# A change to a kernel

A Trainium2 kernel in Tile. Each change is traced through the code before it is run; then its result is given, and at the end why.

## The inputs

From the reference program:

~~~python
D_MODEL = 1024
BATCH = 1
SEQ = 512
DEPTH = 1
CHUNK = 64
EPS = 1e-6
A_HEADS = 8
A_DK = 128
A_DV = 256
CONV_W = 4
B_HEADS = 4
B_DK = 256
B_DV = 512
ROPE_BASE = 10000.0
D_FF = 4 * D_MODEL
A_QK = A_HEADS * A_DK
A_V = A_HEADS * A_DV
B_QK = B_HEADS * B_DK
B_V = B_HEADS * B_DV
IN_SIZES = (A_QK, A_QK, A_V, A_V, A_HEADS, A_HEADS, B_QK, B_QK, B_V, B_V, D_MODEL, D_MODEL)
D_IN = sum(IN_SIZES)
kernel_name = "hybrid_gdn_retention_sandwich_block"
_drawn_inputs = setup_inputs
def setup_inputs(seed: int = 0) -> dict:
    key = jax.random.key(seed)
    ks = jax.random.split(key, 16)
    L = DEPTH
    def nrm(k, shape, fan_in):
        return jax.random.normal(k, shape, jnp.float32) * fan_in ** -0.5
    def gain(k, shape):
        return 1.0 + 0.05 * jax.random.normal(k, shape, jnp.float32)
    x = jax.random.normal(ks[0], (BATCH, SEQ, D_MODEL), jnp.float32)
    dt = jnp.exp(jax.random.uniform(ks[8], (L, A_HEADS), jnp.float32,
                                    minval=math.log(1e-3), maxval=math.log(1e-1)))
    dt_bias = dt + jnp.log(-jnp.expm1(-dt))
    a_log = jnp.log(jax.random.uniform(ks[9], (L, A_HEADS), jnp.float32, minval=1.0, maxval=16.0))
    return {
        "x": x,
        "norm_mix_pre": gain(ks[1], (L, D_MODEL)),
        "norm_mix_post": gain(ks[2], (L, D_MODEL)),
        "norm_mlp_pre": gain(ks[3], (L, D_MODEL)),
        "norm_mlp_post": gain(ks[4], (L, D_MODEL)),
        "w_in": nrm(ks[5], (L, D_MODEL, D_IN), D_MODEL),
        "conv_a": nrm(ks[6], (L, CONV_W, 2 * A_QK + A_V), CONV_W),
        "a_log": a_log,
        "dt_bias": dt_bias,
        "norm_a": gain(ks[7], (L, A_DV)),
        "norm_b": gain(ks[10], (L, B_V)),
        "w_br_a": nrm(ks[11], (L, A_V, D_MODEL), A_V),
        "w_br_b": nrm(ks[12], (L, B_V, D_MODEL), B_V),
        "w_out": nrm(ks[13], (L, D_MODEL, D_MODEL), D_MODEL),
        "w_up": nrm(ks[14], (L, D_MODEL, D_FF), D_MODEL),
        "w_down": nrm(ks[15], (L, D_FF, D_MODEL), D_FF),
    }
def setup_inputs(seed=0):
    import zlib
    import numpy as np
    out = dict(_drawn_inputs(seed))
    spreads = {}
    factors = {}
    for name, (base, spread) in spreads.items():
        noise = np.random.default_rng([zlib.crc32(name.encode()), seed]).standard_normal(out[name].shape)
        drawn = base * np.exp(spread * noise) if base else spread * noise
        out[name] = __import__('jax').numpy.asarray(drawn.astype(out[name].dtype))
    for name, factor in factors.items():
        out[name] = (out[name] * factor).astype(out[name].dtype)
    return out
~~~

## The kernel

This version passes the check below. Parts that the changes do not touch are left out, as marked.

~~~python
import itertools
from contextlib import ExitStack
import numpy as np
import concourse.bass as bass
import concourse.tile as tile
from concourse import mybir
from concourse._compat import with_exitstack
F32 = mybir.dt.float32
F32R = mybir.dt.float32r
I32 = mybir.dt.int32
BF16 = mybir.dt.bfloat16
AF = mybir.ActivationFunctionType
ALU = mybir.AluOpType
PSUM = bass.MemoryType.PSUM
DRAM = bass.MemoryType.DRAM
P = 128
T = 512
D = 1024
EPS = 1e-6
OFF_QA, OFF_KA, OFF_VA, OFF_ZA = 0, 1024, 2048, 4096
# ... lines 21 to 26 stand in the diff
def shape_constants():
    j = np.arange(P)
    ident = np.eye(P, dtype=np.float32)
    tri = (j[:, None] <= j[None, :]).astype(np.float32)
    c_mat = np.concatenate([ident, tri], axis=1)
    inv_freq = np.float32(10000.0) ** (-np.arange(0, 256, 2, dtype=np.float32) / np.float32(256))
    ang = np.arange(T, dtype=np.float32)[:, None] * inv_freq[None, :].astype(np.float32)
    rope = np.stack([np.cos(ang).T, np.sin(ang).T], axis=1).astype(np.float32)
    s = np.arange(P)[:, None]
    t = np.arange(T)[None, :]
    same = (s // 64) == (t // 64)
    past = (s // 64) < (t // 64)
    dist = np.where(same, np.abs(t - s), t - s).astype(np.float64)
    dec = []
    for h in range(4):
        lg = np.float64(np.log1p(-np.exp2(np.float32(-5.0 - h))).astype(np.float32))
        dec.append(np.where(same | past, np.exp(lg * np.maximum(dist, 0)), 0.0) / 16.0)
    decay = np.stack(dec).astype(np.float32)
    return {
        "c_mat": np.ascontiguousarray(c_mat),
        "c_rope": np.ascontiguousarray(rope),
        "c_decay": np.ascontiguousarray(decay),
    }
@with_exitstack
def hybrid_block_kernel(ctx: ExitStack, tc: tile.TileContext, a: dict, out: bass.AP):
    nc = tc.nc
    x_d = a["x"][0]
    w_in = a["w_in"][0]
    w_br = [a["w_br_a"][0], a["w_br_b"][0]]
    w_out, w_up, w_down = a["w_out"][0], a["w_up"][0], a["w_down"][0]
    cp = ctx.enter_context(tc.tile_pool(name="cp", bufs=1))
# ... lines 58 to 65 stand in the diff
    sm = ctx.enter_context(tc.tile_pool(name="sm", bufs=2))
    psm = ctx.enter_context(tc.tile_pool(name="psm", bufs=4, space=PSUM))
    psx = ctx.enter_context(tc.tile_pool(name="psx", bufs=4, space=PSUM))
    dr = ctx.enter_context(tc.tile_pool(name="dr", bufs=2, space=DRAM))
    def mm3(ps, lhs, rhs, first, last):
        lh, ll = lhs
        rh, rl = rhs
        nc.tensor.matmul(ps, lh, rh, start=first, stop=False)
        nc.tensor.matmul(ps, lh, rl, start=False, stop=False)
        nc.tensor.matmul(ps, ll, rh, start=False, stop=last)
    def weights(src, k0, nk, c0, ncols, keep=None, paced=True):
        n = nk * ncols
        i = next(loads)
        pool, tag = raw_pools[i % len(raw_pools)]
        raw = pool.tile([P, 1024], F32, tag=tag, name="raw", bufs=2)
        load = nc.sync.dma_start(
# ... lines 82 to 97 stand in the diff
            lo = ring.tile([P, 1024], F32R, tag="wlo", name="wlo")
        else:
            hi, lo = keep
        with tc.high_priority(ahead):
            nc.scalar.copy(hi[:, :n], raw[:, :n])
            nc.vector.tensor_tensor(lo[:, :n], raw[:, :n], hi[:, :n], ALU.subtract)
        return (
            hi[:, :n].rearrange("p (k c) -> p k c", k=nk),
            lo[:, :n].rearrange("p (k c) -> p k c", k=nk),
        )
    class BlockSums:
        def __init__(self, src, c1, c2, tag):
            def block(kh, c):
# ... lines 111 to 140 stand in the diff
        (a22, a11), a21, a12 = full
        for a, (kh, th) in ((a21, (0, 1)), (a22, (1, 1)), (a11, (0, 0)), (a12, (1, 0))):
            h, l = quarter(xs, kh, th)
            nc.vector.tensor_tensor(a, h, l, ALU.add)
        nc.vector.tensor_tensor(a22, a21, a22, ALU.subtract)
        nc.vector.tensor_tensor(a21, a11, a21, ALU.subtract)
        nc.vector.tensor_tensor(a11, a22, a11, ALU.subtract)
        nc.vector.tensor_tensor(a12, a12, a11, ALU.add)
        for i, a in enumerate((a22, a11, a21, a12)):
            s = form(i)
            nc.scalar.copy(s[:, 0], a)
            nc.vector.tensor_tensor(s[:, 1], a, s[:, 0], ALU.subtract)
            quarters[f"s{i + 1}"] = [s[:, 0], s[:, 1]]
    def bank(pool):
        if pool is psx:
            return [psx.tile([P, T], F32, tag="dl", name="dl", bufs=3) for _ in range(2)]
        return [psm.tile([P, T], F32, tag="mm", name="mm") for _ in range(2)]
    def block_products(src, sums, product):
        def plain(pss, x, kh, c, first):
            for ks in range(2):
                product(pss, x, ks, weights(src, 4 * kh + 2 * ks, 2, c, 512, paced=False), first)
        def summed(pss, x, i, first):
            for ks in range(2):
                product(pss, x, ks, sums.weights(i, ks), first)
        return plain, summed
    def seven(src, c1, c2, sums, product, temp, out):
        plain, summed = block_products(src, sums, product)
# ... lines 168 to 170 left out
        with tc.high_priority(400):
            for t in range(2):
                nc.scalar.copy(p1[t], a[t])
# ... lines 174 to 192 left out
    def token_product(quarters):
        pinned = []
        def product(pss, x, ks, wts, first):
            wh, wl = wts
            xh, xl = quarters[x]
            for t in range(2):
                tt = slice(t * P, (t + 1) * P)
                for kk in range(2):
                    k = 2 * ks + kk
                    lhs, rhs = (xh[:, k, tt], xl[:, k, tt]), (wh[:, kk, :], wl[:, kk, :])
                    for i in range(3):
# ... lines 204 to 207 left out
                        if pinned:
                            tc.keep_in_program_order(m)
                        pinned.append(m)
        return product
    def feature_major(src, xs, c0, ncols, kts, krow0=0):
# ... lines 213 to 215 left out
        for k0 in range(0, kts, step):
            wh, wl = weights(src, krow0 + k0, step, c0, ncols)
# ... lines 218 to 229 left out
    def token_major(src, lhs, c0, kts, krow0=0):
        pss = [psm.tile([P, T], F32, tag="mm", name="mm") for _ in range(4)]
        for k0 in range(0, kts, 2):
            wh, wl = weights(src, krow0 + k0, 2, c0, 512)
# ... lines 234 to 268 left out
    def transpose(ps, src):
        nc.tensor.transpose(ps, src, ident)
# ... lines 271 to 276 left out
    def root(v, pin=lambda ins: ins):
# ... lines 278 to 286 left out
    def rows_to_features(xn, t, dst):
        tt = slice(t * P, (t + 1) * P)
        for half in range(2):
# ... lines 290 to 294 left out
            nc.scalar.copy(dst[0][:, ks, tt], ps)
            nc.vector.tensor_tensor(dst[1][:, ks, tt], ps, dst[0][:, ks, tt], ALU.subtract)
# ... lines 297 to 322 left out
    with tc.tile_pool(name="xp", bufs=2) as xp:
# ... lines 324 to 332 left out
        def keep_warm(n):
            for _ in range(n):
                tc.keep_in_program_order(nc.tensor.matmul(pw, warm[:, 0:P], warm, start=True, stop=True))
        k_acc = cp.tile([P, 4, D], F32R, tag="acc", name="keep")
        kept = [(k_acc[:, 2 * i, :], k_acc[:, 2 * i + 1, :]) for i in range(2)]
        for _ in range(2):
            w = act.tile([P, 2, D], F32R, tag="og", name="keep")
            kept.append((w[:, 0, :], w[:, 1, :]))
        xts, raws = [], []
        for pair in range(2):
            for t in (2 * pair, 2 * pair + 1):
                xt = xp.tile([P, D], F32, tag="x", name="x", bufs=4)
                nc.sync.dma_start(xt, x_d[t * P : (t + 1) * P, :])
                xts.append(xt)
            for j in (2 * pair, 2 * pair + 1):
                raw = xp.tile([P, 1024], F32, tag="kraw", name="kraw", bufs=4)
                nc.sync.dma_start(
                    raw.rearrange("p (k c) -> p k c", k=2),
                    w_in[2 * j * P : (2 * j + 2) * P, OFF_KA : OFF_KA + 512].rearrange("(k p) c -> p k c", p=P),
                )
                raws.append(raw)
                next(loads)
        pin = tc.keep_in_program_order
# ... lines 356 to 361 left out
        def squares(t):
            v = xp.tile([P, 1], F32, tag="xv", name="xv")
            junk = xp.tile([P, D], BF16, tag="junk", name="junk")
            pin(nc.scalar.activation(junk, xts[t], AF.Square, accum_out=v))
            return v
        def rstd(v, into=None):
            pin(nc.vector.tensor_scalar(v, v, 1.0 / D, EPS, ALU.mult, ALU.add))
            return root(v, (lambda ins: into.append(pin(ins))) if into is not None else pin)
        def normed(t, y, engines):
            xn = xp.tile([P, D], F32, tag="xn", name="xn")
            for half, eng in enumerate(engines):
                o, x = (w[:, half * T : half * T + T] for w in (xn, xts[t]))
                if eng is nc.scalar:
# ... lines 375 to 388 left out
        def split_raw(j):
            hi, lo = kept[j]
            pin(nc.scalar.copy(hi, raws[j]))
            pin(nc.vector.tensor_tensor(lo, raws[j], hi, ALU.subtract))
            return [w.rearrange("p (k c) -> p k c", k=2) for w in kept[j]]
# ... lines 394 to 409 left out
        pin(nc.scalar.activation(xn0[:, T:D], xts[0][:, T:D], AF.Copy, scale=y0))
# ... lines 411 to 414 left out
        hi, lo = kept[0]
        pin(nc.scalar.copy(hi, raws[0]))
# ... lines 417 to 419 left out
        k_w = [[w.rearrange("p (k c) -> p k c", k=2) for w in kept[0]]]
# ... lines 421 to 423 left out
        k_w.append(split_raw(1))
# ... lines 425 to 428 left out
        k_w.append(split_raw(2))
# ... lines 430 to 435 left out
        with tc.issue_after(later_in.ins):
# ... lines 437 to 447 left out
        k_w.append(split_raw(3))
# ... lines 449 to 452 left out
        raw = ring.tile([P, 1024], F32, tag="raw", name="raw", bufs=2).rearrange("p (k c) -> p k c", k=8)
        nc.sync.dma_start(raw, w_in[:, OFF_BA : OFF_BA + P].rearrange("(k p) c -> p k c", p=P))
        next(loads)
        ba_w = ring.tile([P, 1024], F32R, tag="whi", name="whi").rearrange("p (k c) -> p k c", k=8)
        with ExitStack() as behind:
            for mark in marks:
                behind.enter_context(tc.issue_after(mark.ins))
            nc.scalar.copy(ba_w[:, :, 0:16], raw[:, :, 0:16])
            nc.vector.tensor_tensor(ba_w[:, :, 16:32], raw[:, :, 0:16], ba_w[:, :, 0:16], ALU.subtract)
# ... lines 462 to 468 left out
        def pinned_transpose(ps, src):
            pin(nc.tensor.transpose(ps, src, ident))
# ... lines 471 to 481 left out
        for ks in (order[:6], order[6:]):
            for t, xn in ((2, xn2), (3, xn3)):
                to_features(t, xn, pss, pinned_transpose, ks)
            for k in ks:
                features(1, k, pss, marks.append)
# ... lines 487 to 498 left out
    class Clock:
        def __init__(self):
            self.now = self.vec = self.tr = 0.0
            self.events = {}
            self.chains = []
        def matmul(self, *args, **kwargs):
            m = tc.keep_in_program_order(nc.tensor.matmul(*args, **kwargs))
            n = args[2].free_size() if hasattr(args[2], "free_size") else int(np.prod(args[2].shape[1:]))
            if args[1].dtype == F32R:
                self.now += 0.0135 + n / 2400
            else:
                self.now += 0.006 + 4 * n / 2400
            return m
        def transpose(self, ps, src, by=None):
            tc.keep_in_program_order(nc.tensor.transpose(ps, src, ident if by is None else by))
            self.now += 0.109
        def vector(self, us, after=0.0):
            self.vec = max(self.vec, self.now + after) + us
            return self.vec - self.now
        def bank(self):
            while self.tr > self.now:
                yield self.tr - self.now
        def done(self, name, after=0.0):
            self.events[name] = self.now + after
        def start(self, chain, after=0.0):
            self.chains.append([self.now + after, chain])
        def ready(self, wait):
# ... lines 526 to 528 left out
        def step(self, item):
            try:
                w = next(item[1])
                item[0] = w if isinstance(w, str) else self.now + w
            except StopIteration:
                self.chains.remove(item)
        def run(self, fillers):
            fillers = list(fillers)
            current = None
            while True:
                due = [c for c in self.chains if self.ready(c[0]) <= self.now]
                if due:
                    self.step(min(due, key=lambda c: self.ready(c[0])))
                    continue
                if current is None:
                    for f in fillers:
                        if all(self.events.get(n, float("inf")) <= self.now for n in f[1]):
# ... lines 546 to 548 left out
                if current is not None:
                    try:
                        next(current)
                    except StopIteration:
                        current = None
                    continue
                if not self.chains:
                    assert not fillers
                    return
                times = [self.ready(c[0]) for c in self.chains]
                times += [max(self.events.get(n, float("inf")) for n in f[1]) for f in fillers]
                t = min(times)
# ... lines 561 to 566 stand in the diff
        step = 1024 // ncols
        for k0 in range(0, kts, step):
            clock.vector(1.2)
            wh, wl = weights(src, krow0 + k0, step, c0, ncols)
            for f in range(nf):
                fs = slice(f * P, (f + 1) * P)
                for kk in range(step):
                    kt = k0 + kk
                    w, x = (wh[:, kk, fs], wl[:, kk, fs]), (xs[0][:, kt, :], xs[1][:, kt, :])
                    for i in range(3):
# ... lines 577 to 584 left out
    def product_tokens(src, c0, kts, finish):
        pss = [psm.tile([P, T], F32, tag="mm", name="mm") for _ in range(4)]
        for k0 in range(0, kts, 2):
            clock.vector(1.2)
            wh, wl = weights(src, k0, 2, c0, 512)
# ... lines 590 to 610 left out
    def small_chain():
        baT = pa2.tile([32, T], F32, tag="st", name="baT")
        for i in range(2):
            nc.scalar.copy(baT[:, i * 256 : i * 256 + 256], pba[0:32, i * 256 : i * 256 + 256])
# ... lines 615 to 622 left out
        with tc.high_priority(SMALL_PRIO):
# ... lines 624 to 636 left out
            tc.keep_in_program_order(nc.scalar.activation(ea, ab[:, 0:8], AF.Exp))
# ... lines 638 to 651 left out
        sums, totals = (pg[:, i, 0:32].rearrange("p (h c) -> p h c", c=4) for i in range(2))
# ... lines 653 to 656 left out
        nc.scalar.copy(g_rows, pg[0:32, 2, :])
        nc.gpsimd.dma_start(g_d, g_rows)
        nc.vector.tensor_scalar(by_head(neg_g), sums, -1.0, None, ALU.mult)
        nc.scalar.activation(by_head(eg), sums, AF.Exp)
        nc.scalar.activation(by_head(egl), totals, AF.Exp)
        nc.vector.tensor_scalar(neg_eg, eg, -1.0, None, ALU.mult)
        for g4 in range(2):
# ... lines 664 to 669 left out
            for i in range(4):
                h = 4 * g4 + i
                for c in range(4):
                    exps.append(
# ... lines 674 to 677 left out
            clock.done(f"decay{g4}", DECAY_US + 5 * g4)
# ... lines 679 to 694 left out
    def conv_silu(ps, ch, y, th=None):
        def tap(j):
            return convw[:, j * 32 + ch : j * 32 + ch + 1]
        with tc.high_priority(CONV_PRIO):
# ... lines 699 to 702 left out
            if th is None:
                with tc.issue_after(exps[-1].ins):
# ... lines 705 to 708 left out
    def to_tokens(src, bank=token_bank):
        pt = bank()
        for c in range(4):
            clock.transpose(pt[:, c, :], src[:, c * P : (c + 1) * P])
        return pt
    def sum_squares(pt, dst):
        for c in range(4):
            junk = sm.tile([P, 480], BF16, tag="junk", name="junk", bufs=1)[:, :P]
            nc.scalar.activation(junk, pt[:, c, :], AF.Square, accum_out=dst[:, c : c + 1])
    ya_marks = []
    quarters = {"11": quarter(xs, 0, 0), "12": quarter(xs, 1, 0), "22": quarter(xs, 1, 1)}
    def acc_rows(t, half):
        return acc_t[:, t, half * 512 : half * 512 + 512]
    def ya_partial(g2, og):
        for half in range(2):
            ws = []
            for pair in range(2):
                pss = bank((psx, psm)[pair])
                for j in range(2):
                    if not pair:
                        ws.append(weights(w_br[0], 4 * g2 + 2 * j, 2, half * 512, 512))
# ... lines 730 to 737 left out
                for i in range(2):
                    dst = acc_rows(2 * pair + i, half)
                    with tc.high_priority(300):
                        added = nc.vector.tensor_tensor(dst, dst, pss[i], ALU.add)
        return added
    def ya_filler(g2):
        def make():
            og = ogs[g2]
            for half in range(2):
                ws = []
                for pair in range(2):
                    pss = [psm.tile([P, T], F32, tag="mm", name="mm") for _ in range(2)]
                    for j in range(2):
                        if not pair:
                            clock.vector(1.2)
                            ws.append(weights(w_br[0], 4 * g2 + 2 * j, 2, half * 512, 512))
                        for i in range(2):
# ... lines 755 to 763 left out
                            if j:
                                dst = acc_rows(t, half)
                                if g2 == 0:
                                    nc.scalar.copy(dst, pss[i])
                                else:
                                    nc.vector.tensor_tensor(dst, dst, pss[i], ALU.add)
                            yield
            clock.done(f"ya{g2}")
        return make
    with delta_rule:
        mt = acc_tile = None
        ssks = [pa2.tile([P, 16], F32, name=f"ssk{g4}") for g4 in range(2)]
        def key_tile(h, ps, th=None):
# ... lines 777 to 779 left out
            with tc.high_priority(KEY_PRIO):
                sum_squares(pt, ssks[h // 4][:, 4 * (h % 4) : 4 * (h % 4) + 4])
                nc.scalar.copy(kd[:, 4 * h : 4 * h + 4, :], pt)
            clock.done(f"key{h}", TOK_US)
        def keys_chain(g4):
            for i in range(4):
                yield f"key{4 * g4 + i}"
            yield f"decay{g4}"
# ... lines 788 to 814 left out
            clock.done(f"mt{g4}")
        rn_all = []
        def base_inverse():
# ... lines 818 to 826 left out
            rn_all.extend((rn, mrb))
            diag = rn.rearrange("p n c -> p (n c)")[:, 0:1024].rearrange("p (n c) -> p n c", c=32)
            blocks = [slice(32 * b, 32 * b + 32) for b in range(4)]
            with tc.high_priority(INV_PRIO):
                for g4 in range(2):
# ... lines 832 to 834 left out
                    for bs in blocks:
                        nc.scalar.copy(diag[bs, ns], mt[bs, ns, bs])
                nc.vector.transpose(mb.rearrange("p (c m) -> p c m", m=32), diag.rearrange("p n c -> p c n"))
                nc.gpsimd.memset(rn[:, :, 32:64], 0.0)
                for j in range(31):
# ... lines 840 to 842 left out
                    parts = [slice(a, b) for a, b in zip(cuts, cuts[1:])]
                    for p in parts:
# ... lines 845 to 851 left out
                    for p in parts:
# ... lines 853 to 855 left out
                nc.scalar.copy(rn[blocks[1], :, 32:64], rn[blocks[1], :, 0:32])
                wide = mb.rearrange("p (n c) -> p n c", c=32)
                nc.vector.transpose(wide.rearrange("p n c -> p c n"), rb3)
                for b in (1, 3, 0, 2):
                    for i in range(2):
                        ns = slice(16 * i, 16 * i + 16)
                        nc.scalar.copy(rt[blocks[b], ns, blocks[b]], wide[blocks[b], ns])
            clock.done("inverse", INV_US)
        def double_blocks():
# ... lines 865 to 908 left out
            clock.done("doubled")
        vts, qfs, rqs, rows_of, ogs, zzs = {}, {}, {}, {}, {}, {}
        def value_chain(g2, f, pss):
# ... lines 912 to 919 left out
            if not early:
                clock.tr = clock.now + TR_US
# ... lines 922 to 926 left out
            clock.done(f"v{g2}{f}", clock.vector(0.7, 0.2) + VT_US)
        def query_chain(g2, pss):
# ... lines 929 to 935 left out
            for hh in range(2):
# ... lines 937 to 939 left out
                clock.tr = clock.now + TR_US
# ... lines 941 to 951 left out
            clock.done(f"q{g2}")
# ... lines 953 to 971 left out
        def gate_filler(g2):
            def make():
                zz = zzs[g2] = pa2.tile([P, 4, T], F32, tag="zz", name="zz")
                def finish(t, ps):
                    with tc.issue_after(exps[-1].ins):
                        nc.scalar.activation(zz[:, t, :], ps, AF.Silu)
                yield from product_tokens(w_in, OFF_ZA + g2 * 512, 8, finish)
                clock.done(f"z{g2}", 1.0)
            return make
        def recurrence(g2):
# ... lines 982 to 985 left out
            for c in range(4):
# ... lines 987 to 990 left out
                if c:
# ... lines 992 to 1000 left out
                    t1 = clock.now
# ... lines 1002 to 1004 left out
                    yield KS_US - (clock.now - t1)
# ... lines 1006 to 1027 left out
                t1 = clock.now
# ... lines 1029 to 1047 left out
                yield PC_US - (clock.now - t1)
# ... lines 1049 to 1053 left out
            nc.vector.tensor_tensor(rstd, rsqrt(v, 8, "o"), rq, ALU.mult)
            rows_of[g2] = rstd
        def gate_chain(g2):
            yield f"z{g2}"
            if g2:
                yield f"ya{g2 - 1}"
            vt, zz, rstd = vts[g2], zzs[g2], rows_of[g2]
            for hh in range(2):
                for t in range(4):
                    ap = vt[:, 2 * hh : 2 * hh + 2, t, :]
                    nc.vector.scalar_tensor_tensor(
# ... lines 1065 to 1072 stand in the diff
            for f in range(4):
                yield from clock.bank()
                ps = token_bank()
                for t in range(4):
                    clock.transpose(ps[:, t, :], vt[:, f, t, :])
                clock.tr = clock.now + TR_US
                hi, lo = og[0][:, f, :], og[1][:, f, :]
                scale = na[:, f % 2 : f % 2 + 1]
                nc.scalar.activation(hi, ps.rearrange("p t c -> p (t c)"), AF.Copy, scale=scale)
                ya_marks.append(
                    nc.vector.scalar_tensor_tensor(
# ... lines 1084 to 1087 left out
            clock.done(f"og{g2}")
# ... lines 1089 to 1107 left out
        def first_keys_filler():
            ths = pa2.tile([P, 4, T], F32, tag="zz", name="th")
            for f in range(4):
                for j in (1, 3):
                    second_half(f, (j,))
                    clock.now += 0.72
# ... lines 1114 to 1125 left out
        for step in first_keys_filler():
            while any(clock.ready(c[0]) <= clock.now for c in clock.chains):
                clock.step(next(c for c in clock.chains if clock.ready(c[0]) <= clock.now))
        acc = cp.tile([P, 8, T], F32, tag="acc", name="acc")
        mt = acc.rearrange("p k t -> p (k t)").rearrange("p (n c) -> p n c", c=P)
        acc_t = acc.rearrange("p k t -> p (k t)").rearrange("p (t d) -> p t d", t=4)
# ... lines 1132 to 1146 left out
                (gate_filler(1), ("gate0",)),
                (ya_filler(1), ("og1",)),
                (value_filler(3), ("og1",)),
                (query_filler(3), ("og1",)),
                (gate_filler(2), ("gate1",)),
                (ya_filler(2), ("og2",)),
                (gate_filler(3), ("gate2",)),
            ]
        )
        prev = ogs[3]
# ... lines 1157 to 1163 stand in the diff
        def tmp(name):
            return pb_.tile([P, T], F32, tag="tm", name=name, bufs=8)
        def values_and_gates(sums, c1, c2, g, out1, out2):
            def out(th, ch, ps, u=None, op=None):
                for t in range(2):
                    row = 2 * th + t
                    if ch:
                        nc.vector.tensor_tensor(g[:, row, :], ps[t], u[t], op)
                        out2(row)
                    elif u is None:
# ... lines 1174 to 1177 left out
            seven(w_in, c1, c2, sums, token_product(quarters), tmp, out)
        def rotary(pss, dst):
            r = [tmp("ro") for _ in range(4)]
            with tc.high_priority(400):
                nc.vector.tensor_tensor(r[0], pss[0], cos, ALU.mult)
                nc.vector.tensor_tensor(r[2], pss[0], sin, ALU.mult)
                nc.vector.tensor_tensor(r[1], pss[1], sin, ALU.mult)
                nc.vector.tensor_tensor(r[3], pss[1], cos, ALU.mult)
            nc.vector.tensor_tensor(r[0], r[0], r[1], ALU.subtract)
            nc.vector.tensor_tensor(r[2], r[2], r[3], ALU.add)
            for i in range(2):
# ... lines 1189 to 1198 stand in the diff
            qs, ks = [qs[:, 0], qs[:, 1]], [ks[:, 0], ks[:, 1]]
            rotary(pss, qs)
            rotary(feature_major(w_in, xs, OFF_KB + h * 256, 256, 8), ks)
# ... lines 1202 to 1207 stand in the diff
                ps = psx.tile([P, T], F32, tag="dl", name="dl", bufs=3)
                for kk in range(2):
                    mm3(
                        ps[:, :n],
                        [ks[j][:, kk, i * P : (i + 1) * P] for j in range(2)],
                        [qs[j][:, kk, t0:T] for j in range(2)],
                        kk == 0,
                        kk == 1,
                    )
# ... lines 1217 to 1223 stand in the diff
            return scs, og
        def features(h, rows):
            return gated_features(rows, lambda f: nb[:, 4 * h + f : 4 * h + f + 1])
        def outputs(h, scs):
            vs = [pb_.tile([P, 4, T], F32R, tag=f"vr{i}", name="vr") for i in range(2)]
            gs = pb_.tile([P, 4, T], F32, tag="kr", name="gs")
            def value(t, p):
                nc.scalar.copy(vs[0][:, t, :], p)
                nc.vector.tensor_tensor(vs[1][:, t, :], p, vs[0][:, t, :], ALU.subtract)
            def gate(t):
                nc.scalar.activation(gs[:, t, :], gs[:, t, :], AF.Silu)
            values_and_gates(vg_sums[h], OFF_VB + h * 512, OFF_GB + h * 512, gs, value, gate)
            o = pb_.tile([P, 4, T], F32, tag="qr", name="o")
            ss = pb_.tile([P, 4], F32, tag="oss", name="oss")
# ... lines 1238 to 1250 left out
            v = pb_.tile([P, 4], F32, tag="ov", name="ov")
# ... lines 1252 to 1258 left out
        def gate_unit(sums, off, gated):
            def out(th, ch, ps, u=None, op=None):
                for t in range(2):
                    src = ps[t]
                    if u is not None:
                        src = tmp("g_s") if th and ch else u[t]
                        with tc.high_priority(400):
                            nc.vector.tensor_tensor(src, ps[t], u[t], op)
                    gated(2 * th + t, ch, src)
            seven(w_in, off, off + 512, sums, token_product(quarters), tmp, out)
        rows = None
        for h in range(4):
            scs, og = scores(h, rows)
            if h == 0:
                def gate_a(t, half, src):
                    ta = tmp("g_t")
# ... lines 1275 to 1283 stand in the diff
                        dst = acc_rows(t, half)
                        if h == 1:
# ... lines 1286 to 1300 stand in the diff
            tb = gates[t // 2][:, t % 2, hs]
            nc.scalar.activation(tb, src, AF.Tanh, scale=0.5)
            m = acc_rows(t, half)
            nc.vector.scalar_tensor_tensor(m, tb, 1.0, m, ALU.add, ALU.mult)
            nc.vector.tensor_tensor(m, m, ya[t // 2][:, t % 2, hs], ALU.add)
# ... lines 1306 to 1316 stand in the diff
            for i in range(2):
                t = 2 * pair + i
                tt = slice(t * P, (t + 1) * P)
                for half in range(2):
                    hs = slice(half * 512, half * 512 + 512)
                    for kt in range(4):
                        mm3(
                            pss[i][half], [o[:, kt, tt] for o in og], [w[:, 0, hs] for w in kept[kt]], kt == 0, kt == 3
                        )
                    m = gates[pair][:, i, hs]
                    nc.vector.scalar_tensor_tensor(m, m, 1.0, pss[i][half], ALU.add, ALU.mult)
                    nc.vector.tensor_tensor(m, m, acc_rows(t, half), ALU.add)
                    ps = psx.tile([P, 4, P], F32, tag="dl", name="tr", bufs=3)
                    for f in range(4):
                        transpose(ps[:, f, :], m[:, f * P : (f + 1) * P])
                    fs = slice(half * 4, half * 4 + 4)
                    nc.scalar.activation(mix[0][:, fs, tt], ps, AF.Copy, scale=0.5)
# ... lines 1334 to 1339 stand in the diff
            w = pm.tile([P, D], F32, tag=tag, name=tag)
            rows_in.append(nc.gpsimd.dma_start(w, vec.partition_broadcast(P)))
            return w
        wpost = broadcast_row(a["norm_mix_post"][0], "post")
        wmlp = broadcast_row(a["norm_mlp_pre"][0], "wmlp")
        x2 = acc.rearrange("p k t -> p (k t)").rearrange("p (t d) -> p t d", t=4)
        hn = [pm.tile([P, 8, T], F32R, tag=f"hn{i}", name="hn") for i in range(2)]
        def row_tiles(src, lhs, krow0, keeps, done, order):
            kept = {}
            for tiles in order:
                pss = [[psm.tile([P, T], F32, tag="mm", name="mm") for _ in range(2)] for _ in tiles]
                def product(i, half, kt):
                    wh, wl = kept[kt]
                    hs = slice(half * 512, half * 512 + 512)
                    mm3(pss[i][half], lhs(kt, tiles[i]), (wh[:, 0, hs], wl[:, 0, hs]), kt == 0, kt == 7)
                if len(tiles) == 2:
                    for kt in range(8):
                        if kt == 6 and len(raw_pools) == 1:
                            raw_pools.append((pm, "raw"))
                        kept[kt] = weights(src, krow0 + kt, 1, 0, D, keeps(kt))
# ... lines 1360 to 1366 left out
                for i, t in enumerate(tiles):
                    done(t, pss[i])
        hss = [slice(half * 512, half * 512 + 512) for half in range(2)]
        def norm_halves(parts):
            ss = sm.tile([P, 2], F32, tag="nh_s", name="nh_s")
            v = sm.tile([P, 2], F32, tag="nh_v", name="nh_v")
            for half, (p, then) in enumerate(parts):
# ... lines 1374 to 1376 left out
            nc.vector.tensor_scalar(v[:, 0:1], ss[:, 0:1], 1.0 / D, EPS, ALU.mult, ALU.add)
            nc.vector.scalar_tensor_tensor(v[:, 1:2], ss[:, 1:2], 1.0 / D, v[:, 0:1], ALU.mult, ALU.add)
            return root(v[:, 1:2])
        def add_normed(t, parts, w):
            fw = pm.tile([P, D], F32, tag="ym", name="fw", bufs=2)
            def weigh(half):
                nc.vector.tensor_tensor(fw[:, hss[half]], parts[half], w[:, hss[half]], ALU.mult)
            y = norm_halves([(p, weigh) for p in parts])
# ... lines 1385 to 1393 left out
        def og_keeps():
            return [halves(act.tile([P, 4, T], F32R, tag="og", name="keep")) for _ in range(2)]
        def four_keeps(pool, tag):
            w = pool.tile([P, 4, D], F32R, tag=tag, name="keep")
            return [(w[:, 2 * i, :], w[:, 2 * i + 1, :]) for i in range(2)]
        def s4_keep():
            return [halves(pm.tile([P, 4, T], F32R, tag="s4", name="keep"))]
# ... lines 1401 to 1413 left out
            mix_done,
            ((2, 3), (0,), (1,)),
        )
        def square_relu(ps, r, dst, u=None, op=None):
            if u is not None:
                nc.vector.tensor_tensor(r, ps, u, op)
                ps = r
            nc.scalar.activation(r, ps, AF.Relu)
            nc.scalar.activation(r, r, AF.Square)
            return split(r, dst) if dst else None
# ... lines 1424 to 1430 stand in the diff
                og = [act.tile([P, 2, 4, 256], F32R, tag="og", name="ffq") for _ in range(2)]
                a2 = act.tile([P, 2, 2, 4, 256], F32R, tag="actT", name="ffq")
                self.a2 = a2
                self.dst = {
                    "11": [og[0][:, 0], og[0][:, 1]],
                    "12": [a2[:, 0, 0], a2[:, 1, 0]],
                    "22": [a2[:, 0, 1], a2[:, 1, 1]],
                }
                self.last = grp == 3
                if self.last:
                    self.dst["21"] = [og[1][:, 0], og[1][:, 1]]
                else:
                    s23 = act.tile([P, 2, 2, 4, 256], F32R, tag="actT", name="ffq")
                    s4 = pm.tile([P, 2, 4, 256], F32R, tag="s4", name="ffq")
                    for i, s in enumerate((og[1], s23[:, 0], s23[:, 1], s4)):
                        self.dst[f"s{i + 1}"] = [s[:, 0], s[:, 1]]
            def fs(self, name, f):
                return [w[:, f : f + 2, :] for w in self.dst[name]]
            def take(self, kh, f, ps, th=None):
                r = self.r[:, kh, :, f, :]
                if th is not None:
                    square_relu(ps, r[:, th], None if th else [w[:, f, :] for w in self.dst["11"]])
                elif kh:
# ... lines 1454 to 1456 left out
                else:
                    square_relu(ps.rearrange("p (h t) -> p h t", h=2), r, None)
                    for th in range(2):
                        name = f"{th + 1}1"
                        if name in self.dst:
                            split(r[:, th], [w[:, f, :] for w in self.dst[name]])
            def first_sums(self, f):
# ... lines 1464 to 1468 left out
                self.sums_mark = split(r11, self.fs("s2", f))[0]
            def other_sums(self):
                split(self.r[:, 1, 1], self.dst["s1"])
                split(self.r[:, 0, 1], self.dst["s3"])
                nc.vector.tensor_tensor(self.r[:, 1, 0], self.r[:, 1, 0], self.r[:, 0, 0], ALU.add)
                split(self.r[:, 1, 0], self.dst["s4"])
        def seven_down(grp, x):
            src = w_down[grp * D : (grp + 1) * D, :]
            plain, summed = block_products(src, down_sums[grp], token_product(x))
            p1, u2 = ([pm.tile([P, T], F32, tag="u", name=n, bufs=4) for _ in range(2)] for n in ("p1", "u2"))
            def add(th, ch, parts, op=ALU.add, new=False):
                with tc.high_priority(400 if new else 0):
                    for t in range(2):
                        dst = facc[:, 2 * th + t, hss[ch]]
                        if new and not grp:
                            nc.scalar.copy(dst, parts[t])
                        else:
                            nc.vector.tensor_tensor(dst, dst, parts[t], op)
            a = bank(psx)
            plain(a, "11", 0, 0, True)
            with tc.high_priority(400):
                for t in range(2):
                    nc.scalar.copy(p1[t], a[t])
# ... lines 1492 to 1501 left out
            c = bank(psx)
            summed(c, "s1", 1, True)
            add(1, 1, c, new=True)
            summed(b, "s3", 3, False)
            with tc.high_priority(400):
                for t in range(2):
                    nc.vector.tensor_tensor(p1[t], p1[t], b[t], ALU.add)
            add(1, 1, p1, ALU.subtract)
            add(1, 0, p1)
            plain(c, "s4", 1, 512, False)
# ... lines 1512 to 1517 stand in the diff
                for th in (None,) if grp or half else (1, 0):
                    tt = slice(0, T) if th is None else slice(256 * th, 256 * th + 256)
                    pss = feature_major(w_up, [h[:, :, tt] for h in hn], grp * 1024 + half * 512, 512, 8)
                    for f in range(4):
                        with tc.high_priority(150 * half):
# ... lines 1523 to 1531 stand in the diff
                seven_down(grp, sq.dst)
            else:
                wk = four_keeps(act, "actT") + s4_keep()
                for i in range(2):
                    h = pm.tile([P, 8, T], F32R, tag=f"hn{i}", name="keep").rearrange("p k t -> p (k t)")
                    wk += [(h[:, j * 1024 : j * 1024 + 1024], h[:, j * 1024 + 1024 : j * 1024 + 2048]) for j in (0, 2)]
                wk += four_keeps(pm, "r4")[:1]
                def ff_tile(kt, t):
                    tt = slice((t % 2) * P, (t % 2 + 1) * P)
                    return [w[:, kt % 4, tt] for w in sq.dst[f"{t // 2 + 1}{kt // 4 + 1}"]]
                def ff_done(t, ps):
                    parts = [facc[:, t, hs] for hs in hss]
                    for half in range(2):
                        nc.vector.tensor_tensor(parts[half], parts[half], ps[half], ALU.add)
                    add_normed(t, parts, wpost)
# ... lines 1547 to 1549 left out
                row_tiles(w_down, ff_tile, grp * 8, lambda kt: wk[kt], ff_done, ((0, 1), (2,), (3,)))
# ... lines 1551 to 1554 left out
def kernel(**inputs):
# ... lines 1556 to 1566 left out
    out = nc.dram_tensor("out_0_dram", (1, T, D), F32, kind="ExternalOutput").ap()
# ... lines 1568 to 1571 left out
~~~

## The check

Each version is built for the chip and then run in the instruction-level simulator with its race detector on. The run must end, and the outputs must be finite and agree with the reference within bounds. A version can fail by a data race, a semaphore race, a deadlock, NaN or inf, wrong values, a read of memory that it has not written, or a refusal by the build. The simulator fills memory that was never written with NaN and refuses most reads of bytes that still belong to an earlier tile. Tile gives a tile its slot at its first write; tiles of one tag take their slots in the order in which the code first writes them, while other ready work may be reordered; a deadlock over slots is found when the kernel is built.

## Change 1, to the kernel above

~~~diff
--- before.py
+++ after.py
@@ -21,6 +21,7 @@
 OFF_BA = 6144
 OFF_QB, OFF_KB, OFF_VB, OFF_GB = 6160, 7184, 8208, 10256
 OFF_GA, OFF_GBR = 12304, 13328
+JOBS_FROM, JOB_US, B_JOBS, M_JOBS = 90.0, 3.6, 1.0, 0.6
 SMALL_US, CONV_US, TOK_US, PK_US, INV_US, DB_US = 10.5, 6.5, 2.5, 2.0, 46, 1.2
 VT_US, KS_US, PX_US, PC_US, GATE_US, FEAT_US, INV_PRIO, CONV_PRIO, SMALL_PRIO, KEY_PRIO, DECAY_US, AHEAD, TR_US, REC_PRIO, OUT_PRIO = 2.5, 2.4, 3.5, 2.4, 11.0, 1.0, 0, 600, 800, 600, 20.0, 700, 2.2, 900, 900
 DFF = 4096
@@ -58,8 +59,8 @@
     ring = ctx.enter_context(tc.tile_pool(name="ring", bufs=3))
     raw_pools = [(ring, "raw")]
     loads = itertools.count()
-    trickle = []
-    later_copies = [32]
+    trickle, later_adds = [], []
+    credit, rate, added = [0.0], [lambda paced: 0.0], [False]
     ahead = [200]
     marks = []
     act = ctx.enter_context(tc.tile_pool(name="act", bufs=2))
@@ -82,16 +83,30 @@
             raw[:, :n].rearrange("p (k c) -> p k c", k=nk),
             src[k0 * P : (k0 + nk) * P, c0 : c0 + ncols].rearrange("(k p) c -> p k c", p=P),
         )
-        if paced and i >= 13 and len(trickle) > later_copies[0]:
-            copy_block(load)
+        pace(load, paced)
         with ExitStack() as behind:
             for mark in marks if i < 9 else ():
                 behind.enter_context(tc.issue_after(mark.ins))
             return split_weights(raw, n, nk, keep, ahead[0] if i >= 6 else 0)
-    def copy_block(load):
+    def pace(load, paced):
+        credit[0] = min(credit[0] + rate[0](paced), 2.0)
+        if credit[0] < 1:
+            return
+        with tc.issue_after(load.ins):
+            while credit[0] >= 1 and (trickle or later_adds):
+                credit[0] -= 1
+                ready = len(later_adds) > -(-len(trickle) // 8) * 8
+                if ready and (added[0] or not trickle):
+                    add_block()
+                elif trickle:
+                    copy_block()
+                added[0] = not added[0]
+    def add_block():
+        dst, src = later_adds.pop(0)
+        tc.keep_in_program_order(nc.gpsimd.dma_start(dst, src, accum_op=ALU.add))
+    def copy_block():
         sums, part, k = trickle.pop(0)
-        with tc.issue_after(load.ins):
-            sums.copy(part, k)
+        sums.copy(part, k)
     def split_weights(raw, n, nk, keep=None, ahead=200):
         if keep is None:
             hi = ring.tile([P, 1024], F32R, tag="whi", name="whi")
@@ -111,30 +126,34 @@
                 return src[4 * kh * P : 4 * (kh + 1) * P, c : c + 512].rearrange("(k p) c -> p k c", p=P)
             self.w12, self.first = block(0, c2), [block(0, c1), block(0, c1), block(1, c2), block(1, c1)]
             self.t = [dr.tile([P, 4, 512], F32, tag=f"{tag}{i}", name="sums", bufs=1) for i in range(4)]
+            self.parts = []
             trickle.extend((self, i, k) for i in (2, 1, 3, 0) for k in (0, 2))
         def copy(self, i, k):
             nc.sync.dma_start(self.t[i][:, k : k + 2, :], self.first[i][:, k : k + 2, :])
         def adds(self):
             for i, k in ((2, 0), (1, 0), (3, 0), (2, 2), (1, 2), (3, 2), (0, 0), (0, 2)):
                 src = (self.w12, self.t[2], self.w12, self.t[1])[i]
-                yield self.t[i][:, k : k + 2, :], src[:, k : k + 2, :]
+                self.parts.append(self.t[i][:, k : k + 2, :])
+                yield self.parts[-1], src[:, k : k + 2, :]
         def weights(self, i, ks):
+            while any(job[0] is self for job in trickle):
+                copy_block()
+            while any(dst is t for dst, src in later_adds for t in self.parts):
+                add_block()
             return block_weights(self.t[i - 1][:, 2 * ks : 2 * ks + 2, :])
     def block_weights(block):
         n = next(loads)
         pool, tag = raw_pools[n % len(raw_pools)]
         raw = pool.tile([P, 1024], F32, tag=tag, name="raw", bufs=2)
-        nc.sync.dma_start(raw.rearrange("p (k c) -> p k c", k=2), block)
+        load = nc.sync.dma_start(raw.rearrange("p (k c) -> p k c", k=2), block)
+        pace(load, False)
         return split_weights(raw, 1024, 2)
     ga_sums = BlockSums(w_in, OFF_GA, OFF_GA + 512, "ga")
     vg_sums = [BlockSums(w_in, OFF_VB + h * 512, OFF_GB + h * 512, f"vg{h}") for h in range(4)]
     gb_sums = BlockSums(w_in, OFF_GBR, OFF_GBR + 512, "gb")
     down_sums = [BlockSums(w_down[grp * D : (grp + 1) * D, :], 0, 512, f"dn{grp}") for grp in range(3)]
-    adds = itertools.chain.from_iterable(sums.adds() for sums in [ga_sums] + vg_sums + [gb_sums] + down_sums)
-    def add_blocks(mark, n):
-        with tc.issue_after(mark.ins):
-            for dst, src in itertools.islice(adds, n):
-                tc.keep_in_program_order(nc.gpsimd.dma_start(dst, src, accum_op=ALU.add))
+    for sums in [ga_sums] + vg_sums + [gb_sums] + down_sums:
+        later_adds.extend(sums.adds())
     def quarter(xs, kh, th):
         return [x[:, 4 * kh : 4 * kh + 4, 256 * th : 256 * th + 256] for x in xs]
     def sum_quarters(xs, full, form, quarters):
@@ -561,6 +580,12 @@
                 assert t < float("inf")
                 self.now = max(self.now, t)
     clock = Clock()
+    last_job = [JOBS_FROM]
+    def by_time(paced):
+        n = max(0.0, (clock.now - last_job[0]) / JOB_US)
+        last_job[0] = max(last_job[0], clock.now)
+        return n
+    rate[0] = by_time
     def product_features(src, xs, c0, ncols, kts, krow0, finish):
         nf = ncols // P
         pss = [psm.tile([P, T], F32, tag="mm", name="mm") for _ in range(nf)]
@@ -1065,8 +1090,6 @@
                         ap, ap, rstd[:, hh * 4 + t : hh * 4 + t + 1], zz[:, t, hh * 256 : hh * 256 + 256].rearrange("p (a n) -> p a n", a=2),
                         ALU.mult, ALU.mult,
                     )
-            if g2:
-                add_blocks(ya_marks[-1], (0, 14, 14, 12)[g2])
             clock.done(f"gate{g2}")
             yield GATE_US
             og = ogs[g2] = [act.tile([P, 4, T], F32R, tag="og", name="og") for _ in range(2)]
@@ -1157,7 +1180,7 @@
         ahead[0] = 200
     with tc.tile_pool(name="pb", bufs=1) as pb_:
         rope = pb_.tile([P, 2, T], F32, name="rope")
-        nc.gpsimd.dma_start(rope, a["c_rope"])
+        nc.scalar.dma_start(rope, a["c_rope"])
         cos, sin = rope[:, 0, :], rope[:, 1, :]
         accb = acc
         ya_d = dr.tile([P, 4, D], F32, tag="ya", name="ya_d", bufs=1)
@@ -1189,10 +1212,8 @@
                 nc.scalar.copy(dst[0][:, i, :], r[2 * i])
                 nc.vector.tensor_tensor(dst[1][:, i, :], r[2 * i], dst[0][:, i, :], ALU.subtract)
         def scores(h, rows):
-            dec = pb_.tile([P, T], F32, tag="dec", name="dec")
-            decay = nc.gpsimd.dma_start(dec, a["c_decay"][h])
-            if h > 1:
-                add_blocks(decay, 8)
+            dec = pb_.tile([P, T], F32, tag="dec", name="dec", bufs=2)
+            nc.scalar.dma_start(dec, a["c_decay"][h])
             pss = feature_major(w_in, xs, OFF_QB + h * 256, 256, 8)
             og = features(h - 1, rows) if rows else None
             qs, ks = (pb_.tile([P, 2, 2, T], F32R, tag=nm, name=nm) for nm in ("qr", "kr"))
@@ -1202,6 +1223,8 @@
             if h == 0:
                 ya_marks.append(ya_partial(3, prev))
             scs = []
+            sall = pb_.tile([P, 2560], F32R, tag="s", name="s")
+            done = 0
             for i in range(4):
                 t0 = min(i * P, 256)
                 n = T - t0
@@ -1217,7 +1240,8 @@
                 n2 = T - i * P
                 sc = tmp("sc")
                 nc.vector.tensor_tensor(sc[:, :n2], ps[:, n - n2 : n], dec[:, :n2], ALU.mult)
-                sh, sl = (pb_.tile([P, n2], F32R, tag=f"s{i}{j}", name="s") for j in range(2))
+                sh, sl = sall[:, done : done + n2], sall[:, done + n2 : done + 2 * n2]
+                done += 2 * n2
                 nc.scalar.copy(sh, sc[:, :n2])
                 nc.vector.tensor_tensor(sl, sc[:, :n2], sh, ALU.subtract)
                 scs.append((sh, sl))
@@ -1275,9 +1299,11 @@
                     nc.scalar.activation(ta, src, AF.Tanh, scale=0.5)
                     dst = acc_rows(t, half)
                     nc.vector.scalar_tensor_tensor(dst, ta, 1.0, dst, ALU.add, ALU.mult)
+                raw_pools.append((pb_, "ych"))
+                rate[0] = lambda paced: B_JOBS * paced
                 gate_unit(ga_sums, OFF_GA, gate_a)
                 for t in range(4):
-                    nc.gpsimd.dma_start(ya_d[:, t, :], acc_t[:, t, :])
+                    nc.scalar.dma_start(ya_d[:, t, :], acc_t[:, t, :])
             else:
                 for half, pss in branch_partial(w_br[1], og, 4 * (h - 1)):
                     for t in range(4):
@@ -1286,15 +1312,12 @@
                             nc.scalar.copy(dst, pss[t])
                         else:
                             nc.vector.tensor_tensor(dst, dst, pss[t], ALU.add)
-            if h == 0:
-                raw_pools.append((pb_, "ych"))
-                later_copies[0] = 16
             rows = outputs(h, scs)
         og = features(3, rows)
         ya, gates = [], []
         for i in range(2):
             ya.append(pb_.tile([P, 2, D], F32, tag=f"vr{i}", name="ya"))
-            kept = nc.gpsimd.dma_start(ya[i], ya_d[:, 2 * i : 2 * i + 2, :])
+            kept = nc.scalar.dma_start(ya[i], ya_d[:, 2 * i : 2 * i + 2, :])
             gates.append(pb_.tile([P, 2, D], F32, tag=("qr", "kr")[i], name="tb"))
         def gate_b(t, half, src):
             hs = slice(half * 512, half * 512 + 512)
@@ -1306,11 +1329,11 @@
         gate_unit(gb_sums, OFF_GBR, gate_b)
         kept = []
         for i in (1, 0, 3, 2):
-            keep = None
             if i != 2:
                 w = pf.tile([P, 2, D], F32R, tag=f"f{i}", name="keep")
-                keep = w[:, 0, :], w[:, 1, :]
-            kept.append(weights(w_br[1], 12 + len(kept), 1, 0, D, keep))
+            else:
+                w = pb_.tile([P, 2560], F32R, tag="s", name="keep")[:, 0:2048].rearrange("p (a c) -> p a c", a=2)
+            kept.append(weights(w_br[1], 12 + len(kept), 1, 0, D, (w[:, 0, :], w[:, 1, :])))
         mix = [act.tile([P, 8, T], F32R, tag="actT", name="actT") for _ in range(2)]
         for pair in (1, 0):
             pss = [[psm.tile([P, T], F32, tag="mm", name="mm") for _ in range(2)] for _ in range(2)]
@@ -1334,6 +1357,7 @@
                     nc.vector.scalar_tensor_tensor(mix[1][:, fs, tt], ps, 0.5, mix[0][:, fs, tt], ALU.mult, ALU.subtract)
         raw_pools.pop()
     forms.close()
+    rate[0] = lambda paced: 0.0
     with tc.tile_pool(name="pm", bufs=1) as pm:
         rows_in = []
         def broadcast_row(vec, tag):
@@ -1424,7 +1448,6 @@
         def split(r, dst):
             return nc.scalar.copy(dst[0], r), nc.vector.tensor_tensor(dst[1], r, dst[0], ALU.subtract)
         wpost = broadcast_row(a["norm_mlp_post"][0], "post")
-        later_copies[0] = 8
         class Squares:
             def __init__(self, grp):
                 self.r = pm.tile([P, 2, 2, 4, 256], F32, tag="r4", name="r4")
@@ -1512,6 +1535,7 @@
             add(0, 1, c, new=True)
             add(0, 1, u2, ALU.subtract)
         facc = pm.tile([P, 4, D], F32, tag="facc", name="facc")
+        rate[0] = lambda paced: M_JOBS * paced
         for grp in range(4):
             sq = Squares(grp)
             for half in range(2):
@@ -1523,9 +1547,6 @@
                             sq.take(half, f, pss[f], th)
                             if half and f % 2 and not sq.last:
                                 sq.first_sums(f - 1)
-            if grp < 2:
-                later_copies[0] = 0
-                add_blocks(sq.sums_mark, 8)
             if not sq.last:
                 sq.other_sums()
             if grp < 3:
~~~

### Trace

1. Hunks in order.
 - Constants `JOBS_FROM, JOB_US, B_JOBS, M_JOBS` appear.
 - `later_copies` becomes `later_adds`, `credit`, `rate` and `added`.
 - `weights` calls `pace(load, paced)`, which issues copies on SP and accumulating adds on GpSimd.
 - `BlockSums` keeps `parts`, and its `weights` drains outstanding jobs. `block_weights` also paces.
 - `add_blocks` is gone; the add list is filled at once.
 - `by_time` becomes the rate after `clock`.
 - The add calls in the gate chain, `scores` and the MLP loop go.
 - The `c_rope`, `c_decay` and `ya_d` transfers move from the GpSimd queue to the ACT queue; `dec` gets two buffers.
 - Eight score tiles become one `sall` of 2560 columns, tag `s`.
 - The `ych` raw pool is appended earlier. The third kept index, `i == 2`, uses tag `s` instead of the ring.
 - `rate` becomes 0 after `forms.close()`, then `M_JOBS`.

2. Can an add be issued before its copy? Nine sums give 72 copies and 72 adds, both lists in the same sums order. At the start `len(later_adds) > -(-len(trickle) // 8) * 8` is 72 > 72, false, so copies go first. With 71 to 65 copies left the rounded value is still 72. At 64 left, 72 > 64 holds and the eight ga adds may go. With 63 left the rounded value is still 64, so adds stop when 64 remain. A middle case: 40 copies left means four sums are copied, and adds stop at 40, also four sums. At the end, 0 copies left makes the test `len(later_adds) > 0`. No add precedes the copies of its own sums in program order.

3. Does the `while credit[0] >= 1` loop end? Each pass subtracts 1 from at most 2.0. When `ready` is false, `trickle` is non-empty, because an empty one with adds left makes `ready` true. When `ready` is true and `added[0]` is false, a copy goes if there is one. Each pass does one job, and both lists empty stops it.

4. Can a sum be read before it is complete? `weights(self, i, ks)` first runs `copy_block()` until no job of this sums remains, then `add_block()` while `dst is t`. The identity test needs the same object: `self.parts.append(...)` followed by `yield self.parts[-1]` gives it, and `later_adds.extend(sums.adds())` exhausts the generator before use. Popping from the front also forces adds of earlier sums; their copies came earlier in `trickle`, so they are out. The `down_sums[2]` case, last in both lists, empties both. All adds of a sums therefore stand before its first `block_weights` load.

5. Program order is not completion order: the Trainium skill's DMA page warns that a DMA reading what another wrote, and any accumulating DMA beside another access, must wait for the earlier completion semaphore. Here the copies are on SP, adds on GpSimd, reads on SP, all through `dr` tiles `self.t[i]`, so the dependences are on tile accesses and Tile supplies the waits. The add order (2,0), (1,0), (3,0), ..., (0,0) makes `t[1] += t[2]` follow `t[2] += w12`, and `t[0] += t[1]` comes last. The calculated sums are unchanged. Accumulation stays on `nc.gpsimd`, as that page requires.

6. Could the new edges make a cycle? `tc.issue_after(load.ins)` binds only instructions on the load's engine, SP; it puts a copy after a load traced before it. Adds are on GpSimd, pinned in traced order, and each depends on copies or adds traced earlier. Each sums tile has its own tag with `bufs=1`, so no slot is shared. All edges point backward in program order.

7. Removed marks: `add_blocks(ya_marks[-1], ...)`, `add_blocks(decay, 8)` and the `sums_mark` call only placed adds. No wait for data went with them. `self.sums_mark` stays assigned but unused in the printed lines. Does any remaining printed line name `later_copies`, `add_blocks` or `adds`? The three call sites and three assignments are all deleted. Left-out lines are not judged.

8. Names: `rate[0]` starts as a zero function, so loads before `clock` do nothing. `by_time` reads `clock.now` and `last_job`, both defined. Local `added` in `ya_partial` shadows the list only there. With `now = 97.2`, n = 2 gives two jobs, then `last_job` is 97.2. After the clock phase its first call still yields the time since `last_job`, and then it yields 0 until `B_JOBS` is set. `B_JOBS * paced` is 0 for `paced=False`, so the forced drain covers plain and summed loads.

9. `sall`: n2 is 512, 384, 256, 128. Offsets: i=0 uses 0:512 and 512:1024, i=1 1024:1792, i=2 1792:2304, i=3 2304:2560. It ends at exactly 2560 and no regions overlap. Bytes: the old tags were 2 × (2048+1536+1024+512) = 10240; the new one is 2560 × 4 = 10240. The slices start at multiples of 4 bytes, and the type remains F32R for the matmuls.

10. Slot of `s`: head h+1 writes it after `outputs(h, scs)` was traced, whose matmuls are the readers of `scs`. `features(h - 1, rows)` takes `rows`, not `scs`. The keep tile comes after `outputs(3, scs)` and `gate_unit(gb_sums...)`. Its view `[:, 0:2048]` splits into two 1024-column halves; `split_weights` writes both entirely before `w[:, 0, hs]` is read. No wait points from an old reader to a new writer, so the slot frees.

11. ACT-queue transfers are plain copies: same dtype, SBUF or DRAM only, legal for HWDGE. `c_rope` is [128, 2, 512], `c_decay[h]` [128, 512]. `dec` with two slots: head 2 waits for head 0's vector multiplies, all earlier. `ya_d` is written from `acc_t` before head 1's `nc.scalar.copy(dst, ...)` overwrites those rows; both accesses are on the tile and so are ordered. The reload into `ya` follows the write of `ya_d`.

12. Earlier `raw_pools.append((pb_, "ych"))`: ga loads alternate between two tags with `bufs=2`. Each raw tile is read only by its two split operations, so its slot returns. `raw_pools.pop()` still removes it. Other users of `ych`, if any, stand in left-out lines.

13. Space: only `dec` grows, by 2048 bytes per partition. The allocations of `pf` and `cp` are not wholly printed, so the total cannot be formed. The visible tags of `pb` (rope 4096, tm 16384, dec 4096, qr and kr 16384, vr 16384, s 10240, ych 8192) make 75776, beside act's 49152 and ring's 32768. This leaves a build refusal possible but not shown.

14. No fault is established. The riskiest new access is the sum read in `block_weights` after paced adds, closed by `while any(dst is t for dst, src in later_adds for t in self.parts)` with Tile's tile dependences. The remaining doubt is the 2048 bytes of `dec`, then an unseen slot order. The forecast is a pass.

Verdict before the run: it passes the check (chance of passing: 84 in 100).

### Result

The version passed the check.

## Why change 1 passed

A near version produced NaN or inf:

~~~text
NonfiniteError: sums_99 has 131072 nan elements, 100%
~~~

From that version to this one:

~~~diff
--- before.py
+++ after.py
@@ -98,10 +98,14 @@
                 ready = len(later_adds) > -(-len(trickle) // 8) * 8
                 if ready and (added[0] or not trickle):
-                    dst, src = later_adds.pop(0)
-                    tc.keep_in_program_order(nc.gpsimd.dma_start(dst, src, accum_op=ALU.add))
+                    add_block()
                 elif trickle:
-                    sums, part, k = trickle.pop(0)
-                    sums.copy(part, k)
+                    copy_block()
                 added[0] = not added[0]
+    def add_block():
+        dst, src = later_adds.pop(0)
+        tc.keep_in_program_order(nc.gpsimd.dma_start(dst, src, accum_op=ALU.add))
+    def copy_block():
+        sums, part, k = trickle.pop(0)
+        sums.copy(part, k)
     def split_weights(raw, n, nk, keep=None, ahead=200):
         if keep is None:
@@ -123,4 +127,5 @@
             self.w12, self.first = block(0, c2), [block(0, c1), block(0, c1), block(1, c2), block(1, c1)]
             self.t = [dr.tile([P, 4, 512], F32, tag=f"{tag}{i}", name="sums", bufs=1) for i in range(4)]
+            self.parts = []
             trickle.extend((self, i, k) for i in (2, 1, 3, 0) for k in (0, 2))
         def copy(self, i, k):
@@ -129,6 +134,11 @@
             for i, k in ((2, 0), (1, 0), (3, 0), (2, 2), (1, 2), (3, 2), (0, 0), (0, 2)):
                 src = (self.w12, self.t[2], self.w12, self.t[1])[i]
-                yield self.t[i][:, k : k + 2, :], src[:, k : k + 2, :]
+                self.parts.append(self.t[i][:, k : k + 2, :])
+                yield self.parts[-1], src[:, k : k + 2, :]
         def weights(self, i, ks):
+            while any(job[0] is self for job in trickle):
+                copy_block()
+            while any(dst is t for dst, src in later_adds for t in self.parts):
+                add_block()
             return block_weights(self.t[i - 1][:, 2 * ks : 2 * ks + 2, :])
     def block_weights(block):
~~~

The change makes copies and adds depend on credit (`by_time`, then `B_JOBS * paced`, then `M_JOBS * paced`), so nothing in the pacing guarantees that a sum is finished when its weights are wanted. `summed` reads `self.t[i - 1]` straight from DRAM, and a load traced before the copy has no earlier writer to depend on. What keeps it right is the pair of loops in `BlockSums.weights`: `while any(job[0] is self for job in trickle)` traces the remaining copies, and `while any(dst is t ...)` the remaining adds, both before `block_weights`. Tile then orders the load after them. `self.parts` makes the identity test work, since the yielded object is the stored one.

The near version lacks those loops and `self.parts`; the other lines that differ only move the same calls into helpers. Its message reports 131072 NaN elements, 100%; 128 × 2 × 512 = 131072, one half-block of a `[P, 4, 512]` sum. Never-written memory is NaN in the simulator, so likely a `block_weights` load came before that half's copy; the message names no instruction. The `ready` test already keeps adds behind the copies of their own sum.

The deciding rule comes from the code and the stated check: a value must be written, in traced order, before it is read. The near version on a chip: not run.

The trace in hindsight. The forecast was right, for the right cause: step 4 decided it.

Step 1: "The third kept index, `i == 2`" is false. The loop runs over `(1, 0, 3, 2)`, so `i == 2` is the fourth and last entry of `kept`.

Step 5: "`t[0] += t[1]` comes last" is false. The tuple gives `t[0] += w12` last, and `t[3] += t[1]`, which in each half follows the add into that half of `t[1]`.

Step 7: "three assignments" counts only the stores of 16, 8 and 0 into `later_copies[0]`; the lines that define `later_copies` and the variable `adds` go as well, and the name `adds` stays as a method of `BlockSums`.

Step 8: "the forced drain covers plain and summed loads" is false. `plain` calls the outer `weights`, which reads `src` and drains nothing; only `summed` drains, and `plain` needs none.

Step 13: the list of visible tags of `pb` omits the small `oss` and `ov`, so 75776 is slightly low.

Steps 7, 12 and 13 left matters to unseen lines or totals; the pass settles the space doubt for `dec` and the unseen slot orders in the build and simulator only.

To carry over. When DRAM precomputation is moved from fixed points to a credit-paced queue, check that each consumer traces every outstanding producer of its own buffer before its read, because Tile orders a read only after writes already traced.
